# A change to a kernel

A Trainium2 kernel in Tile for eight cores. Each change is traced through the code before it is run; then its result is given, and at the end why.

## The inputs

From the reference program:

~~~python
D_MODEL = 1024
BATCH = 1
SEQ = 1024
DEPTH = 1
CHUNK = 64
Q_BLOCK = 128
PLE_DIM = 256
GDN_HEADS = 4
GDN_DK = 128
GDN_DV = 128
GDN_CONV = 4
MLA_HEADS = 4
MLA_NOPE = 128
MLA_ROPE = 64
MLA_V = 128
MLA_Q_LORA = 384
MLA_KV_LORA = 256
ROPE_THETA = 10000.0
D_FF = 2816
FFN_CONV = 3
ALPHA = (2.0 * DEPTH) ** 0.25
BETA = (8.0 * DEPTH) ** -0.25
NORM_EPS = 1e-6
GDN_QK = GDN_HEADS * GDN_DK
GDN_VW = GDN_HEADS * GDN_DV
D_IN = 2 * GDN_QK + 2 * GDN_VW + 2 * GDN_HEADS + MLA_Q_LORA + MLA_KV_LORA + MLA_ROPE
D_MIX = GDN_VW + MLA_HEADS * MLA_V
kernel_name = "hybrid_gdn_mla_convffn_deepnorm"
_drawn_inputs = setup_float32
def setup_float32(seed: int = 0) -> dict:
    key = jax.random.key(0)
    ks = jax.random.split(key, 24)
    f32 = jnp.float32
    L = DEPTH
    def nrm(k, shape, scale):
        return jax.random.normal(k, shape, f32) * scale
    dt = jnp.exp(jax.random.uniform(ks[5], (L, GDN_HEADS), f32, math.log(1e-3), math.log(1e-1)))
    return {
        "x": nrm(ks[0], (BATCH, SEQ, D_MODEL), 1.0),
        "p": nrm(ks[1], (L, BATCH, SEQ, PLE_DIM), 1.0),
        "w_in": nrm(ks[2], (L, D_MODEL, D_IN), D_MODEL ** -0.5),
        "gdn_conv_w": nrm(ks[3], (L, GDN_CONV, 2 * GDN_QK + GDN_VW), GDN_CONV ** -0.5),
        "gdn_a_log": jnp.log(jax.random.uniform(ks[4], (L, GDN_HEADS), f32, 1.0, 16.0)),
        "gdn_dt_bias": dt + jnp.log(-jnp.expm1(-dt)),
        "gdn_norm_g": 1.0 + nrm(ks[6], (L, GDN_DV), 0.02),
        "mla_q_norm_g": 1.0 + nrm(ks[7], (L, MLA_Q_LORA), 0.02),
        "mla_w_q_up": nrm(ks[8], (L, MLA_Q_LORA, MLA_HEADS * (MLA_NOPE + MLA_ROPE)), MLA_Q_LORA ** -0.5),
        "mla_kv_norm_g": 1.0 + nrm(ks[9], (L, MLA_KV_LORA), 0.02),
        "mla_w_kv_up": nrm(ks[10], (L, MLA_KV_LORA, MLA_HEADS * (MLA_NOPE + MLA_V)), MLA_KV_LORA ** -0.5),
        "w_out": nrm(ks[11], (L, D_MIX, D_MODEL), BETA * D_MIX ** -0.5),
        "ln1_g": 1.0 + nrm(ks[12], (L, D_MODEL), 0.02),
        "ln1_b": nrm(ks[13], (L, D_MODEL), 0.02),
        "ffn_w_up": nrm(ks[14], (L, D_MODEL, 2 * D_FF), D_MODEL ** -0.5),
        "ffn_conv_w": nrm(ks[15], (L, FFN_CONV, 2 * D_FF), FFN_CONV ** -0.5),
        "ffn_conv_b": nrm(ks[16], (L, 2 * D_FF), 0.01),
        "ffn_w_down": nrm(ks[17], (L, D_FF, D_MODEL), BETA * D_FF ** -0.5),
        "ple_w_gate": nrm(ks[18], (L, D_MODEL, D_MODEL), D_MODEL ** -0.5),
        "ple_b_gate": nrm(ks[19], (L, D_MODEL), 0.01),
        "ple_w_proj": nrm(ks[20], (L, PLE_DIM, D_MODEL), BETA * PLE_DIM ** -0.5),
        "ln2_g": 1.0 + nrm(ks[21], (L, D_MODEL), 0.02),
        "ln2_b": nrm(ks[22], (L, D_MODEL), 0.02),
    }
def setup_float32(seed=0):
    import zlib
    import numpy as np
    out = dict(_drawn_inputs(seed))
    spreads = {}
    factors = {'gdn_a_log': 2.87,
     'gdn_norm_g': 39.16,
     'mla_q_norm_g': 8.0,
     'mla_kv_norm_g': 8.0,
     'ln1_g': 2.844,
     'ln1_b': 2.722,
     'ffn_conv_b': 8.0,
     'ple_b_gate': 200.0,
     'ln2_g': 20.707,
     'ln2_b': 21.331}
    for name, (base, spread) in spreads.items():
        noise = np.random.default_rng([zlib.crc32(name.encode()), seed]).standard_normal(out[name].shape)
        drawn = base * np.exp(spread * noise) if base else spread * noise
        out[name] = __import__('jax').numpy.asarray(drawn.astype(out[name].dtype))
    for name, factor in factors.items():
        out[name] = (out[name] * factor).astype(out[name].dtype)
    return out
def setup_inputs():
    return {k: jnp.asarray(v).astype(jnp.bfloat16) for k, v in setup_float32(0).items()}
~~~

## The kernel

This version passes the check below. Parts that the changes do not touch are left out, as marked.

~~~python
import ml_dtypes
import numpy as np
import concourse.bass as bass
from concourse import mybir
from concourse.libnrt import PhysicalAddress, get_dma_mask_from_physical, logical_to_physical_core_id
F32 = mybir.dt.float32
BF = mybir.dt.bfloat16
ALU = mybir.AluOpType
ACT = mybir.ActivationFunctionType
AX = mybir.AxisListType
RG = [list(range(8))]
ALPHA = 2.0**0.25
EPS = 1e-6
BIG = 1e30
SC = 192.0**-0.5
DUMP = None
KB = 1024
def input_shard_spec():
    return {"p": (None, None, ("core_a", "core_b", "hbm"), None)}
def _bf(a):
    return np.ascontiguousarray(a).astype(ml_dtypes.bfloat16)
def _tables():
    i = np.arange(128)
    t, s = i[:, None], i[None, :]
    blk = lambda n: (t // n) == (s // n)
    mats = [np.eye(128)]
    mats.append((t <= s) * 1.0)
    mats.append(np.where(s >= t, 0.0, -BIG))
    mats.append((blk(8) & (s > t)) * 1.0)
    mats.append((blk(8) & (s < t)) * 1.0)
    for n in (8, 16, 32, 64):
        mats.append((blk(2 * n) & (t // n % 2 == 0) & (s // n % 2 == 1)) * -1.0)
    constb = _bf(np.concatenate(mats, 1))
    inv = 10000.0 ** (-np.arange(0, 64, 2, dtype=np.float64) / 64)
    ang = np.arange(1024)[:, None] * inv[None, :]
    cos, sin = np.cos(ang), np.sin(ang)
    ropet = np.concatenate([cos, sin], 1).astype(np.float32)
    ct = np.concatenate([cos, cos], 1).T.reshape(64, 8, 128).transpose(1, 0, 2)
    st = np.concatenate([-sin, sin], 1).T.reshape(64, 8, 128).transpose(1, 0, 2)
    ropef = np.concatenate([ct, st], 1).reshape(8 * 128, 128).astype(np.float32)
    key_chunk = np.arange(1024) // 64
    mk = np.zeros((8, 2, 1024))
    for c in range(8):
        for r in range(2):
            mk[c, r] = np.where(key_chunk <= 2 * c + r, 0.0, -BIG)
    ind = np.zeros((2, 4, 128))
    ind[0, :, :64] = 1
    ind[1, :, 64:] = 1
    sel = np.zeros((8, 128, 9))
    for c in range(8):
# ... lines 51 to 54 left out
class _Region:
    def __init__(self, pool, base, end):
        self.pool, self.at, self.end = pool, base, end
    def tile(self, shape, dtype, name, bufs=1):
        n = 4 if dtype == F32 else 2
        for d in shape[1:]:
            n *= d
        n = (n + 31) // 32 * 32
        off = self.at
        self.at += n * bufs
        assert self.at <= self.end, (name, self.at, self.end)
        return self.pool.tile(shape, dtype, name=name, offset=off, bufs=bufs), off
def kernel(tc, ins, outs):
    nc = tc.nc
    V, S, G, T = nc.vector, nc.scalar, nc.gpsimd, nc.tensor
    ins = {k: v[tuple(slice(None) for _ in v.shape)] for k, v in ins.items()}
    I = {k: v[0] for k, v in ins.items()}
# ... lines 72 to 74 left out
    def dump(name, ap):
        if DUMP is not None:
            DUMP(nc, name, ap)
    def mm(out, l, r, start, stop, **kw):
        return T.matmul(out, l, r, start=start, stop=stop, **kw)
    def bc(ap, axis, n):
        a = ap.unsqueeze(axis)
        sh = list(a.shape)
        sh[axis] = n
        return a.to_broadcast(sh)
    nosync = mybir.DependencyInfo(mybir.DependencyClass.NoSync, mybir.DependencyReason.DATA)
    def after(inst, prev):
        tc.add_manual_dep(inst.ins, prev.ins.name, nosync, reason="activation table order")
        return inst
    def last_send():
        return next(i.name for i in reversed(nc.cur_bb.bb.instructions) if type(i).__name__.startswith("InstRemoteDMABroadcast"))
    flat = lambda t: t[:].rearrange("p a b -> p (a b)")
    bulk = []
    def ld(dst, src, behind=None):
        i = nc.sync.dma_start(out=dst, in_=src)
        if behind is not None:
            tc.add_manual_dep(i.ins, behind, sync_dep, reason="leave the queue to the exchange")
        if len(bulk) >= 3:
            tc.add_manual_dep(i.ins, bulk[-3], sync_dep, reason="keep the queue short ahead of the exchanges")
        bulk.append(i.ins.name)
    with tc.sbuf_pool(name="sb", bufs=1) as pool, tc.psum_pool(name="psA", bufs=4) as psA, tc.psum_pool(
        name="psB", bufs=1
    ) as psB:
        def bankA():
            return psA.tile([128, 512], F32, name="bankA")
        def bankB():
            return psB.tile([128, 512], F32, name="bankB", bufs=4, offset=0)
        def tbankA():
            return psA.tile([128, 8, 128], BF, name="tbankA", tag="bankA")
        def tbankB():
            return psB.tile([128, 8, 128], BF, name="tbankB", tag="bankB", bufs=4, offset=0)
# ... lines 111 to 115 left out
        RA = _Region(pool, oA, oB)
        A = lambda shape, dt, name: RA.tile(shape, dt, name)[0]
        x_t = A([128, 1024], BF, "x_t")
        cb = A([128, 9, 128], BF, "cb")
        sel = A([128, 9], F32, "sel")
        colsE = A([128, 48], F32, "colsE")
# ... lines 122 to 127 left out
        eps_c = A([128, 1], F32, "eps_c")
        mhalf = A([128, 4], F32, "mhalf")
        fold = A([128, 64], BF, "fold")
        ident = cb[:, 0, :]
        Uinc = cb[:, 1, :]
        at = lambda shape, dt, name, off: pool.tile(shape, dt, name=name, offset=off)
        WUP = [128, 8, 2, 256]
# ... lines 135 to 144 left out
        def load_wup(j, off=None, behind=None):
            if off is not None:
                wup[j] = at(WUP, BF, f"wup{j}", off)
            for g in range(2):
                c0 = g * 2816 + j * 256
                ld(wup[j][:, :, g, :], I["ffn_w_up"][:, c0 : c0 + 256].rearrange("(k p) n -> p k n", p=128), behind)
        def load_wdn(j, behind=None):
            wdn[j] = at([128, 2, 1024], BF, f"wdn{j}", oE + (j + (j > 4)) * 4 * KB)
            ld(wdn[j][:], I["ffn_w_down"][j * 256 : (j + 1) * 256, :].rearrange("(k p) n -> p k n", p=128), behind)
        eG1, eG2, eM, eC = oE, oE + 31 * KB, oE + 54 * KB, oE + 86 * KB
        R1, R2, RM, RC = (
            _Region(pool, eG1, eG2),
            _Region(pool, eG2, eM),
# ... lines 158 to 160 left out
        G1 = lambda shape, dt, name, bufs=1: R1.tile(shape, dt, name, bufs)[0]
        G2 = lambda shape, dt, name, bufs=1: R2.tile(shape, dt, name, bufs)[0]
        M = lambda shape, dt, name, bufs=1: RM.tile(shape, dt, name, bufs)[0]
        C = lambda shape, dt, name, bufs=1: RC.tile(shape, dt, name, bufs)[0]
        Q4 = [128, 4, 128]
        V.memset(ones[:], 1.0)
        V.memset(eps_c[:], EPS)
        V.memset(mhalf[:], -0.5)
        i_set6a = S.preload_act_table_set("natural_log_exp_and_others")
        diag_, oDiag = RC.tile([128, 6144], BF, "diag")
# ... lines 171 to 173 left out
        halo, oHalo = RM.tile([3, 1024], BF, "halo")
        def load_win(tl, a, b, t0=0):
            ld(tl[:, :, t0 : t0 + b - a], I["w_in"][:, a:b].rearrange("(k p) n -> p k n", p=128))
# ... lines 177 to 183 left out
        KR = M([66, 1024], BF, "KR")
        nc.sync.dma_start(out=x_t[:], in_=I["x"][bass.ds(pid * 128, 128), :])
        nc.sync.dma_start(out=cb[:, 0, :], in_=constb_h[:, 0:128])
        nc.sync.dma_start(out=w_b8[:], in_=I["w_in"][:, 2048:2056].rearrange("(k p) n -> p k n", p=128))
        nc.sync.dma_start(out=rowsE[:], in_=I["gdn_conv_w"].rearrange("t (c f) -> (t c) f", f=128))
        nc.sync.dma_start(out=halo[:], in_=I["x"][bass.ds((pid * 128 + 1021) % 1024, 3), :])
        nc.sync.dma_start(out=sel[:], in_=sel_h[bass.ds(pid * 128, 128), :])
        load_win(w_k, 512, 1024)
        nc.sync.dma_start(out=cb[:, 1:9, :], in_=constb_h[:, 128:1152].rearrange("p (a b) -> p a b", b=128))
        load_win(w_v, 1024, 1536)
        load_win(w_ab, 2056, 2760)
# ... lines 195 to 198 left out
        G.dma_start(out=ad[:, 0, :], in_=ins["gdn_a_log"].to_broadcast([128, 4]))
        G.dma_start(out=ad[:, 1, :], in_=ins["gdn_dt_bias"].to_broadcast([128, 4]))
        G.dma_start(out=rowsF[0:3, :], in_=ins["mla_q_norm_g"].rearrange("o (c f) -> (o c) f", f=128))
        G.dma_start(out=rowsF[3:5, :], in_=ins["mla_kv_norm_g"].rearrange("o (c f) -> (o c) f", f=128))
        G.dma_start(out=rowsF[5:6, :], in_=ins["gdn_norm_g"])
        G.dma_start(out=rowsF[6:14, :], in_=ins["ln1_g"].rearrange("o (c f) -> (o c) f", f=128))
        G.dma_start(out=rowsF[14:22, :], in_=ins["ln1_b"].rearrange("o (c f) -> (o c) f", f=128))
# ... lines 206 to 208 left out
        w_pp, oPP = RM.tile([128, 2, 1024], BF, "w_pp")
# ... lines 210 to 216 left out
        def load_w_out(h, behind=None):
            ld(w_out[:, 4 * h : 4 * h + 4, :], I["w_out"][512 * h : 512 * h + 512, :].rearrange("(k p) n -> p k n", p=128), behind)
        def load_w_pg(h, behind=None):
            ld(w_pg[:, 4 * h : 4 * h + 4, :], I["ple_w_gate"][512 * h : 512 * h + 512, :].rearrange("(k p) n -> p k n", p=128), behind)
# ... lines 221 to 228 left out
        def warmup(n):
            warm = bankB()
            for _ in range(n):
                mm(warm[:, 0:128], ones[:], ones[:], True, True)
# ... lines 233 to 236 left out
        V.tensor_copy(xT[:, 0:4, 3:131], tb[:, 0:4, :])
        S.copy(xT[:, 4:8, 3:131], tb[:, 4:8, :])
        tc_ = tbankB()
        T.transpose(tc_[:, 0, 0:48], rowsE[:], cb[0:48, 0, 0:48])
        V.tensor_copy(colsE[:], tc_[:, 0, 0:48])
        th = tbankA()
        for k in range(8):
            T.transpose(th[:, k, 0:3], halo[:, k * 128 : (k + 1) * 128], cb[0:3, 0, 0:3])
        V.tensor_scalar(xT[:, :, 0:3], th[:, :, 0:3], sel[:, 8:9], None, ALU.mult)
        warmup(40)
        colsEb = C([128, 48], BF, "colsEb")
        V.tensor_copy(colsEb[:], colsE[:])
        def make_diag(base, eng):
            cw_ = colsEb[:].rearrange("p (j i) -> p i j", i=12)[:, base : base + 4, :]
            for d in range(4):
                eng.tensor_tensor(diag[:, base + d], bc(ident, 1, 4), bc(cw_[:, d, :], 2, 128), ALU.mult)
        make_diag(4, V)
        make_diag(8, G)
        make_diag(0, G)
        f512 = lambda name: pool.tile([128, 512], F32, name=name, tag="f512", offset=oF, bufs=3)
        oF = eG1 + 25 * KB
        def proj(base, wt, bank, grp, st):
            if grp[0] == 0:
                st["ps"] = bank()
            elif grp[0] == 3:
                st["ps"] = bank()
            ps = st["ps"]
            for d in grp:
                n = d % 3
# ... lines 266 to 269 left out
            if grp[-1] == 3:
                S.copy(pT[:, base + 3, :], ps[:, 0:131])
        def conv(base, bank, grp, st):
            if grp[0] == 0:
                st["cv"] = bank()
            cv = st["cv"]
            for d in grp:
                for j in range(4):
                    mm(cv[:, d * 128 : (d + 1) * 128], diag[:, base + d, j, :], pT[:, base + d, j : j + 128], j == 0, j == 3)
        def silu2_into(dst, src):
            t = f512("t")
            after(S.activation(t[:], src, ACT.Tanh, scale=0.5), i_set0)
            V.scalar_tensor_tensor(dst, t[:], 1.0, src, ALU.add, ALU.mult)
        kT = G1(Q4, BF, "kT")
        sk, sv, sq_ = {}, {}, {}
        ps_ab = bankB()
        for k in range(8):
            mm(ps_ab[:, 0:8], xT[:, k, 3:131], w_b8[:, k, :], k == 0, k == 7)
        ab = G1([128, 8], F32, "ab")
        V.tensor_tensor(ab[:, 0:4], ps_ab[:, 0:4], ad[:, 1, :], ALU.add)
        V.tensor_scalar(ab[:, 4:8], ps_ab[:, 4:8], -1.0, None, ALU.mult)
        nab = G1([128, 8], F32, "nab")
        V.scalar_tensor_tensor(nab[:], ab[:], -1.0, ab[:], ALU.mult, ALU.min)
        after(S.activation(nab[:], nab[:], ACT.Exp), i_set6a)
        S.activation(nab[:], nab[:], ACT.Ln, bias=1.0)
        sp = G1([128, 8], F32, "sp")
        V.scalar_tensor_tensor(sp[:], ab[:], 0.0, nab[:], ALU.max, ALU.add)
        ea = G1([128, 4], F32, "ea")
        i_ea = after(S.activation(ea[:], ad[:, 0, :], ACT.Exp), i_set6a)
        g = G1([128, 4], F32, "g")
        V.scalar_tensor_tensor(g[:], sp[:, 0:4], -1.0, ea[:], ALU.mult, ALU.mult)
        sb = G1([128, 4], F32, "sb")
        i_sb = S.activation(sb[:], sp[:, 4:8], ACT.Exp, scale=-0.5)
        ghl = G1([128, 2, 4], BF, "ghl")
        V.tensor_copy(ghl[:, 0, :], g[:])
        V.tensor_tensor(ghl[:, 1, :], g[:], ghl[:, 0, :], ALU.subtract)
        sbB = G1(Q4, BF, "sbB")
        V.tensor_copy(sbB[:], bc(sb[:], 2, 128))
        proj(4, w_k, bankA, (0, 1, 2), sk)
        proj(4, w_k, bankA, (3,), sk)
        gB = G1([128, 2, 4, 128], BF, "gB")
        ps_c = bankB()
        for n in range(2):
            mm(ps_c[:, 0:4], Uinc, ghl[:, n, :], n == 0, n == 1)
        for n in range(2):
            mm(ps_c[:, 4:8], ones[:], ghl[:, n, :], n == 0, n == 1)
        cc = G1([128, 8], F32, "cc")
        V.tensor_copy(cc[:], ps_c[:, 0:8])
        ngc = G1([128, 4], F32, "ngc")
        V.tensor_scalar(ngc[:], cc[:, 0:4], -1.0, None, ALU.mult)
        V.tensor_copy(gB[:].rearrange("p a b c -> p (a b) c"), bc(ghl[:].rearrange("p a b -> p (a b)"), 2, 128))
        ps_sb = bankB()
        for h in range(4):
# ... lines 323 to 328 left out
        for h in range(4):
            o = ps_rq[:, h * 128 : (h + 1) * 128]
            mm(o, gB[:, 0, h, :], Uinc, True, False)
            mm(o, gB[:, 1, h, :], Uinc, False, False)
            mm(o, ident, cb[:, 2, :], False, True)
        sq = G1(Q4, BF, "sq")
        V.tensor_tensor(sq[:], kT[:], kT[:], ALU.mult)
        proj(8, w_v, bankB, (0,), sv)
# ... lines 337 to 343 left out
        V.tensor_tensor(ksb[:], ps_sb[:], flat(kT), ALU.mult)
        kp = G2(Q4, BF, "kp")
        V.tensor_tensor(flat(kp), ksb[:], rk[:], ALU.mult)
        Eq = G2(Q4, BF, "Eq")
        for h in range(4):
            after(S.activation(Eq[:, h, :], ps_rq[:, h * 128 : (h + 1) * 128], ACT.Exp, bias=ngc[:, h : h + 1]), i_set6)
        ex = G2([128, 12], F32, "ex")
        kdl = G1([128, 4], F32, "kdl")
        V.tensor_tensor(kdl[:], cc[:, 4:8], cc[:, 0:4], ALU.subtract)
        after(S.activation(ex[:, 0:8], cc[:], ACT.Exp), i_set6)
        i_ex = after(S.activation(ex[:, 8:12], kdl[:], ACT.Exp), i_set6)
        i_set0 = after(S.preload_act_table_set("exp_and_others"), i_ex)
        sbh = G2([128, 4], F32, "sbh")
        V.tensor_scalar(sbh[:], sb[:], 0.5, None, ALU.mult)
        V.tensor_tensor(fold[:], ident[:, 0:64], ident[:, 64:128], ALU.add)
        proj(8, w_v, bankB, (1, 2), sv)
        tbe = tbankA()
        for h in range(4):
            T.transpose(tbe[:, h, :], Eq[:, h, :], ident)
        El8 = G1(Q4, BF, "El8")
        V.tensor_tensor(El8[:], tbe[:, 0:4, :], bc(cb[:, 4, :], 1, 4), ALU.mult)
        proj(8, w_v, bankB, (3,), sv)
        kvs = M([128, 640], BF, "kvs")
        G.memset(kvs[:, 512:640], 0.0)
        st = M([128, 8], F32, "st")
        kvf = M([128, 320], F32, "kvf")
        junk = M([128, 384], BF, "junk")
        rt = M([128, 4, 32], F32, "rt")
        kr = M([128, 64], BF, "kr")
        abq, oAbq = RM.tile([128, 384], F32, "abq")
        KV = at([128, 8, 640], BF, "KV", oD + 8192)
        pst = {}
        def f_lat(nm, a, b, c0, c1):
            if a == 0:
                pst[nm] = bankB()
            for k in range(a, b):
                mm(pst[nm][:, 0 : c1 - c0], xT[:, k, 3:131], w_ab[:, k, c0:c1], k == 0, k == 7)
        def f_kv():
            f_lat("kv", 6, 8, 384, 704)
            ps_kv = pst["kv"]
            V.tensor_copy(kvf[:, 256:320], ps_kv[:, 256:320])
            S.activation(junk[:, 0:256], ps_kv[:, 0:256], ACT.Square, accum_out=st[:, 0:1])
            G.tensor_scalar(st[:, 1:2], st[:, 0:1], 1.0 / 256, EPS, ALU.mult, ALU.add)
            G.tensor_tensor(st[:, 2:3], st[:, 1:2], mhalf[:, 0:1], ALU.pow)
            V.tensor_scalar(kvs[:, 0:256], ps_kv[:, 0:256], st[:, 2:3], None, ALU.mult)
            cos_, sin_ = ropet[:, 0:32], ropet[:, 32:64]
            G.tensor_tensor(rt[:, 0, :], kvf[:, 256:288], cos_, ALU.mult)
            G.tensor_tensor(rt[:, 1, :], kvf[:, 288:320], sin_, ALU.mult)
            G.tensor_tensor(rt[:, 2, :], kvf[:, 256:288], sin_, ALU.mult)
            G.tensor_tensor(rt[:, 3, :], kvf[:, 288:320], cos_, ALU.mult)
            G.tensor_tensor(kr[:, 0:32], rt[:, 0, :], rt[:, 1, :], ALU.subtract)
            G.tensor_tensor(kr[:, 32:64], rt[:, 2, :], rt[:, 3, :], ALU.add)
        def f_cq():
            f_lat("cq", 6, 8, 0, 384)
            ps_cq = pst["cq"]
            S.copy(abq[:], ps_cq[:, 0:384])
            rF = tbankB()
            T.transpose(rF[:, 0, 0:22], rowsF[:], cb[0:22, 0, 0:22])
            V.tensor_copy(colsF[:], rF[:, 0, 0:22])
        def f_tbl():
            tbl = tbankB()
            for l in range(2):
                T.transpose(tbl[:, l, :], kvs[:, l * 128 : (l + 1) * 128], ident)
            T.transpose(tbl[0:64, 2, :], kr[:], ident)
            V.tensor_copy(kvs[:, 256:512], tbl[:, 0:2, :].rearrange("p a b -> p (a b)"))
            V.tensor_copy(kvs[0:64, 512:640], tbl[0:64, 2, :])
            with tc.collective(replica_groups=RG, shared_outs=[KV[:]], sems=1) as c1:
                (r1,) = c1.sems
                c1.remote_dma_broadcast_einops(KV[:], kvs[:], remote_sem=r1, repeat="R p f -> S p R f")
                c1.wait_inc(r1, 16, acquire=[KV[:]])
        rhsu, oRhsu = R2.tile([128, 4, 256], BF, "rhsu")
        kdq = G2([128, 4, 256], BF, "kdq")
        vT = G2(Q4, BF, "vT")
        qT = G2(Q4, BF, "qT")
        base = G2([128, 4, 256], BF, "base")
        egr, oEgr = R2.tile(Q4, BF, "egr")
        qsq = G2(Q4, BF, "qsq")
        rq = G2([128, 4], F32, "rq")
        ptT = M([128, 2, 128], BF, "ptT")
        def f_tbk():
            tbk = tbankB()
            for h in range(4):
                T.transpose(tbk[:, h, :], kp[:, h, :], ident)
            V.tensor_tensor(rhsu[:, :, 0:128], tbk[:, 0:4, :], bc(ex[:, 0:4], 2, 128), ALU.mult)
            V.tensor_tensor(kdq[:, :, 0:128], tbk[:, 0:4, :], bc(ex[:, 8:12], 2, 128), ALU.mult)
        def f_r0():
            ps_r0 = bankA()
            for h in range(4):
                o = ps_r0[:, h * 128 : (h + 1) * 128]
                mm(o, gB[:, 0, h, :], Uinc, True, False)
                mm(o, gB[:, 1, h, :], Uinc, False, True)
            S.activation(flat(egr), ps_r0[:], ACT.Exp)
        G.tensor_tensor(base[:, :, 0:128], bc(ident, 1, 4), bc(ex[:, 4:8], 2, 128), ALU.mult)
        def f_tbv():
            tbv = tbankB()
            for h in range(4):
                T.transpose(tbv[:, h, :], vT[:, h, :], ident)
            V.tensor_tensor(rhsu[:, :, 128:256], tbv[:, 0:4, :], bc(sbh[:], 2, 128), ALU.mult)
        def f_qk():
            ps_qk = bankA()
            for h in range(4):
                mm(ps_qk[:, h * 128 : (h + 1) * 128], kp[:, h, :], qT[:, h, :], True, True)
            V.tensor_tensor(kdq[:, :, 128:256], ps_qk[:].rearrange("p (a b) -> p a b", b=128), Eq[:], ALU.mult)
        def f_qn():
            ps_qn = bankA()
            for h in range(4):
                mm(ps_qn[:, h : h + 1], qsq[:, h, :], ones[:, 0:1], True, True)
            V.tensor_scalar(rq[:], ps_qn[:, 0:4], 4.0 * EPS, 128.0, ALU.add, ALU.mult)
            G.tensor_tensor(rq[:], rq[:], mhalf[:], ALU.pow)
        cqh, oCqh = RM.tile([128, 384], BF, "cqh")
        cqT = M([128, 3, 128], BF, "cqT")
        wqs = M([128, 3, 4, 128], BF, "wqs")
        wkT = at([128, 8, 128], BF, "wkT", oHalo)
        qn = A(Q4, BF, "qn")
        rr = at(Q4, BF, "rr", oAbq)
        qa, oQA = RM.tile([128, 2, 4, 128], BF, "qa")
        mq = {}
        def f_cqT():
            S.activation(junk[:, 0:384], abq[:], ACT.Square, accum_out=st[:, 3:4])
            G.tensor_scalar(st[:, 4:5], st[:, 3:4], 1.0 / 384, EPS, ALU.mult, ALU.add)
            G.tensor_tensor(st[:, 5:6], st[:, 4:5], mhalf[:, 0:1], ALU.pow)
            V.tensor_scalar(cqh[:], abq[:], st[:, 5:6], None, ALU.mult)
            wv = w_qu[:].rearrange("p k (h f) -> p k h f", f=192)
            for k in range(3):
                G.tensor_copy(wqs[:, k, :, 0:64], wv[:, k, :, 128:192])
                G.tensor_copy(wqs[:, k, :, 64:96], wv[:, k, :, 160:192])
                G.tensor_copy(wqs[:, k, :, 96:128], wv[:, k, :, 128:160])
            tbq = tbankB()
            for k in range(3):
                T.transpose(tbq[:, k, :], cqh[:, k * 128 : (k + 1) * 128], ident)
            V.tensor_tensor(cqT[:], tbq[:, 0:3, :], bc(colsF[:, 0:3], 2, 128), ALU.mult)
        def f_wkT():
            tbw = tbankB()
            for h in range(4):
                for l in range(2):
                    T.transpose(tbw[:, h * 2 + l, :], w_kv[:, l, h * 256 : h * 256 + 128], ident)
            S.copy(wkT[:], tbw[:])
        def f_qnope():
            ps = bankB()
            for h in range(4):
                for k in range(3):
                    mm(ps[:, h * 128 : (h + 1) * 128], w_qu[:, k, h * 192 : h * 192 + 128], cqT[:, k, :], k == 0, k == 2)
            S.copy(flat(qn), ps[:])
        def f_qrope(i):
            ps = bankA()
            if i == 0:
                for h in range(4):
                    for k in range(3):
                        mm(ps[:, h * 128 : (h + 1) * 128], wqs[:, k, h, :], cqT[:, k, :], k == 0, k == 2)
                V.tensor_tensor(rr[:], ps[:].rearrange("p (a b) -> p a b", b=128), bc(ropef[:], 1, 4), ALU.mult)
            else:
                mm(ps[0:64, :], fold[:], flat(rr), True, True)
                S.copy(qr[0:64].rearrange("p a b -> p (a b)"), ps[0:64, :])
        def f_qa(l):
            ps = bankA()
            for h in range(4):
                mm(ps[:, h * 128 : (h + 1) * 128], wkT[:, h * 2 + l, :], qn[:, h, :], True, True)
            S.activation(qa[:, l].rearrange("p a b -> p (a b)"), ps[:], ACT.Copy, scale=colsF[:, 3 + l : 4 + l])
        ps_zt = {}
        def f_z(a, b):
            if a == 0:
                ps_zt["z"] = bankA()
            for k in range(a, b):
                mm(ps_zt["z"][:], xT[:, k, 3:131], w_z[:, k, :], k == 0, k == 7)
        def f_pp(n):
            if n == 0:
                tb = tbankA()
                for k in range(2):
                    T.transpose(tb[:, k, :], p_t[:, k * 128 : (k + 1) * 128], ident)
                V.tensor_copy(ptT[:], tb[:, 0:2, :])
                return
            ps = bankA()
            for k in range(2):
                mm(ps[:], ptT[:, k, :], w_pp[:, k, (n - 1) * 512 : n * 512], k == 0, k == 1)
            S.copy(pp[:, (n - 1) * 512 : n * 512], ps[:])
        def f_conv(base, g, st_, dst=None, bank=bankB):
            conv(base, bank, g, st_)
            if dst is not None:
                silu2_into(flat(dst), st_["cv"][:])
        def f_qdone():
            V.tensor_tensor(base[:, :, 128:256], qT[:], egr[:], ALU.mult)
            S.activation(flat(qsq), flat(qT), ACT.Square)
            f_qk()
        fills = [
            (960, lambda: f_lat("kv", 0, 3, 384, 704)),
            (960, lambda: f_lat("kv", 3, 6, 384, 704)),
            (640, f_kv),
            (1024, lambda: f_conv(8, (0, 1), sv)),
            (1024, lambda: f_conv(8, (2, 3), sv, vT)),
            (1152, lambda: f_lat("cq", 0, 3, 0, 384)),
            (1152, lambda: f_lat("cq", 3, 6, 0, 384)),
            (800, f_cq),
            (512, f_tbk),
            (384, f_tbl),
            (384, f_cqT),
            (512, f_tbv),
            (1024, f_wkT),
            (1536, f_qnope),
            (1536, lambda: f_qrope(0)),
            (1024, lambda: f_qa(0)),
            (512, lambda: f_qrope(1)),
            (1024, lambda: f_qa(1)),
            (1048, lambda: proj(0, w_q, bankA, (0,), sq_)),
            (1048, lambda: proj(0, w_q, bankA, (1,), sq_)),
            (1048, lambda: proj(0, w_q, bankA, (2,), sq_)),
            (1048, lambda: proj(0, w_q, bankA, (3,), sq_)),
            (1024, lambda: f_conv(0, (0, 1), sq_, None, bankA)),
            (1024, lambda: f_conv(0, (2, 3), sq_, qT, bankA)),
            (1024, f_r0),
            (1024, lambda: f_z(0, 2)),
            (1024, lambda: f_z(2, 4)),
            (1024, lambda: f_z(4, 6)),
            (1024, lambda: f_z(6, 8)),
        ]
        early = len(fills) - 18
        def piece(n=1):
            for _ in range(n):
                if fills:
                    fills.pop(0)[1]()
        owed = [0]
        def fillt(cols):
            owed[0] += cols
            while fills and owed[0] >= fills[0][0] // 2:
                c, fn = fills.pop(0)
                owed[0] -= c
                fn()
            if not fills:
                owed[0] = 0
        P2 = [128, 2, 128]
        fillt(1900)
        ps_g = [bankA(), bankA()]
        for h in range(4):
            mm(ps_g[h // 2][:, (h % 2) * 128 : (h % 2 + 1) * 128], kp[:, h, :], kp[:, h, :], True, True)
        fillt(1000)
        GT = G1(Q4, BF, "GT")
        oCT = R1.at
        CT = [G1(Q4, BF, f"CT{l}") for l in range(4)]
        oXX = R1.at
        R1.at += 2 * 2 * 1024
        oY = R1.at
        R1.at += 2 * 4 * 512
        oNN = R1.at
        R1.at += 2 * 2 * 1024 + 2 * 512
        assert R1.at <= oF, (R1.at - eG1)
        NN, W2, W4, XX = [None] * 2, [None] * 2, [None] * 2, [None] * 2
        def newXX(p):
            return pool.tile([128, 2, 2, 128], BF, name=f"XX{p}", tag=f"XX{p}", offset=oXX + p * 2048, bufs=2)
        def cp(p, dst, src):
            if p == 0:
                V.tensor_copy(dst, src)
            else:
                S.copy(dst, src)
        Y = [[at(P2, BF, f"Y{p}{l}", oY + (p * 4 + l) * 512) for l in range(4)] for p in range(2)]
        for p in range(2):
            for l in range(4):
                G.memset(Y[p][l][:], 0.0)
        f4 = lambda t: t[:].rearrange("p k h f -> p (k h f)")
        for p in range(2):
            hs_ = slice(2 * p, 2 * p + 2)
            pg3 = ps_g[p][:, 0:256].rearrange("p (a b) -> p a b", b=128)
            NN[p] = at([128, 2, 2, 128], BF, f"NN{p}", oNN + p * 1024)
            V.tensor_tensor(GT[:, hs_, :], pg3, Eq[:, hs_, :], ALU.mult)
            V.tensor_tensor(NN[p][:, 0], pg3, El8[:, hs_, :], ALU.mult)
            V.tensor_tensor(NN[p][:, 1], GT[:, hs_, :], bc(cb[:, 3, :], 1, 2), ALU.mult)
            for l in range(4):
                G.tensor_tensor(CT[l][:, hs_, :], GT[:, hs_, :], bc(cb[:, 5 + l, :], 1, 2), ALU.mult)
            XX[p] = newXX(p)
            V.tensor_tensor(
                XX[p][:].rearrange("p k h f -> p (k h) f"), bc(ident, 1, 4), NN[p][:].rearrange("p k h f -> p (k h) f"), ALU.subtract
            )
        def rg(ps, k, d):
            return ps[:, (k * 2 + d) * 128 : (k * 2 + d + 1) * 128]
        def apply(p, left, rt_):
            ps = bankA()
            mm(ps[:], ident, f4(left), True, False)
            for d in range(2):
                mm(rg(ps, 0, d), left[:, 1, d, :], rt_(d), False, False)
                mm(rg(ps, 1, d), rt_(d), left[:, 1, d, :], False, d == 1)
            nx = newXX(p)
            cp(p, f4(nx), ps[:])
            return nx
        for p in range(2):
            ps = bankA()
            for d in range(2):
                mm(rg(ps, 0, d), NN[p][:, 1, d, :], NN[p][:, 0, d, :], True, True)
                mm(rg(ps, 1, d), NN[p][:, 0, d, :], NN[p][:, 1, d, :], True, True)
            W2[p] = at([128, 2, 2, 128], BF, f"W2{p}", oNN + 2048 + p * 1024)
            cp(p, f4(W2[p]), ps[:])
            fillt(900)
        for p in range(2):
# ... lines 634 to 636 left out
            W4[p] = at(P2, BF, f"W4{p}", oNN + 4096 + p * 512)
            cp(p, flat(W4[p]), ps[:, 0:256])
            XX[p] = apply(p, XX[p], lambda d: W2[p][:, 0, d, :])
        fillt(900)
        for p in range(2):
            XX[p] = apply(p, XX[p], lambda d: W4[p][:, d, :])
        fillt(900)
        def blocks(ap, n, odd):
            v = ap.rearrange("p h (m e n) -> p h m e n", e=2, n=n)
            return v[:, :, :, odd, :]
        def blk1(ap, n, odd):
            return ap.rearrange("p (m e n) -> p m e n", e=2, n=n)[:, :, odd, :]
        for l in range(4):
            n = 8 << l
            pair = lambda t: t.rearrange("p (h m n) -> p h m n", h=2, n=n)
            for p in range(2):
                ps = bankA()
                for d in range(2):
                    mm(ps[:, d * 64 : (d + 1) * 64], CT[l][:, 2 * p + d, :], blk1(XX[p][:, 0, d, :], n, 0), True, True)
                cp(p, blocks(Y[p][l][:], n, 0), pair(ps[:, 0:128]))
            fillt(600)
            for p in range(2):
                ps = bankA()
                for kind in ((0, 1) if l < 3 else (1,)):
                    X = XX[p][:, kind]
                    o = ps[:, kind * 128 : kind * 128 + 128]
                    if p:
                        mm(o, ident, blocks(X, n, kind), True, False)
                    for d in range(2):
                        if kind == 0:
                            a, b = XX[p][:, 1, d, :], blk1(Y[p][l][:, d, :], n, 0)
                        else:
                            a, b = Y[p][l][:, d, :], blk1(XX[p][:, 1, d, :], n, 1)
                        mm(o[:, d * 64 : (d + 1) * 64], a, b, p == 0, p == 0 or d == 1)
                for kind in ((0, 1) if l < 3 else (1,)):
                    X = blocks(XX[p][:, kind], n, kind)
                    o = pair(ps[:, kind * 128 : kind * 128 + 128])
                    if p == 0:
                        V.tensor_tensor(X, o, X, ALU.add)
                    else:
                        S.copy(X, o)
            fillt(900)
        while any(fn is f_tbv for _, fn in fills):
            fills.pop(0)[1]()
        wn = G2(Q4, BF, "wn")
        uu = G2(Q4, BF, "uu")
        gz = G2(Q4, BF, "gz")
        for p in range(2):
            ps = bankA()
            for d in range(2):
                mm(ps[:, d * 256 : (d + 1) * 256], XX[p][:, 1, d, :], rhsu[:, 2 * p + d, :], True, True)
            pv = ps[:].rearrange("p (a b) -> p a b", b=256)
            V.tensor_scalar(wn[:, p * 2 : p * 2 + 2, :], pv[:, :, 0:128], -1.0, None, ALU.mult)
            S.copy(uu[:, p * 2 : p * 2 + 2, :], pv[:, :, 128:256])
        fillt(900)
        snd = at([128, 8, 192], BF, "snd", oD)
        CTt = G2(Q4, BF, "CTt")
        psa = bankA()
        for h in range(4):
# ... lines 696 to 703 left out
        V.tensor_copy(sv_[:, :, 0, 0:128], pa3)
        S.copy(sv_[:, :, 1, 0:128], pa3)
        V.tensor_copy(snd[:, :, 128:192], psb[:].rearrange("p (a b) -> p a b", b=64))
        AB, oAB = R2.tile([128, 8, 192], BF, "AB")
# ... lines 708 to 714 left out
        load_w_pg(1, t2)
        while len(fills) > early:
            piece()
        mid = tc.manual_schedule(engines={mybir.EngineType.DVE, mybir.EngineType.Activation})
# ... lines 719 to 721 left out
        PT = at([128, 4, 8, 128], BF, "PT", oXX)
# ... lines 723 to 725 left out
        def scan(n):
            ps = bankA()
            mm(ps[:, 0:64], AB[:, n, 0:128], Sall[:, n, :], True, True)
            return lambda: V.tensor_tensor(Sall[:, n + 1, :], ps[:, 0:64], AB[:, n, 128:192], ALU.add)
        def scores(h):
            sc = xsc[h] = psB.tile([128, 1024], F32, name=f"sc{h % 2}", offset=(h % 2) * 4096)
            for n in range(2):
                o = sc[:, n * 512 : (n + 1) * 512]
                for l in range(2):
                    mm(o, qa[:, l, h, :], KV[:, n * 4 : n * 4 + 4, 256 + l * 128 : 384 + l * 128], l == 0, False)
                mm(o, qr[:, h, :], KR[:, n * 512 : (n + 1) * 512], False, True)
        def smax(h):
            V.reduce_max(mx[:, h, 0:1], xsc[h][:], AX.X)
            V.tensor_scalar(mx[:, h, 1:2], mx[:, h, 0:1], -SC, None, ALU.mult)
        def sexp(h):
            S.activation(Ps[h], xsc[h][:], ACT.Exp, bias=mx[:, h, 1:2], scale=SC, accum_out=mx[:, h, 2:3])
        def snorm(h):
            V.reciprocal(mx[:, h, 3:4], mx[:, h, 2:3])
            V.tensor_scalar(Ps[h], Ps[h], mx[:, h, 3:4], None, ALU.mult)
        def trans(h):
            tb = xtr[h] = tbankA()
            for r in range(8):
                T.transpose(tb[:, r, :], Ps[h][:, r * 128 : (r + 1) * 128], ident)
        def tcopy(h, eng):
            eng(PT[:, h], xtr[h][:])
        def olat(h):
            ps = xol[h] = bankA()
            for l in range(2):
                for r in range(8):
                    mm(ps[:, l * 128 : (l + 1) * 128], KV[:, r, l * 128 : (l + 1) * 128], PT[:, h, r, :], r == 0, r == 7)
        def oscale(h):
            V.tensor_tensor(
                ol[:, h], xol[h][:, 0:256].rearrange("p (a b) -> p a b", b=128), bc(colsF[:, 3:5], 2, 128), ALU.mult
            )
        def wvup(h):
            ps = bankA()
            for l in range(2):
                mm(ps[:, 0:128], w_kv[:, l, h * 256 + 128 : h * 256 + 256], ol[:, h, l, :], l == 0, l == 1)
            S.copy(catT[:, 4 + h, :], ps[:, 0:128])
        V.tensor_copy(KR[0:64, :].rearrange("p (r f) -> p r f", f=128), KV[0:64, :, 512:640])
        G.memset(Sall[:, 0, :], 0.0)
# ... lines 767 to 774 left out
        for n in range(1, 7):
            add = scan(n)
            if n == 1:
                sexp(1)
# ... lines 779 to 782 left out
            else:
                piece()
            add()
            if n == 2:
                snorm(1)
            if n == 3:
                tcopy(0, S.copy)
        with tc.collective(replica_groups=RG, shared_outs=[Sin[:]], sems=1) as c3:
            (r3,) = c3.sems
# ... lines 792 to 810 left out
        oscale(1)
        while fills:
            piece()
        trans(2)
        V.tensor_tensor(base[:, :, 128:256], qT[:], egr[:], ALU.mult)
        snorm(3)
        tcopy(2, V.tensor_copy)
        S.activation(flat(qsq), flat(qT), ACT.Square)
        silu2_into(flat(gz), ps_zt["z"][:])
        f_qk()
# ... lines 821 to 823 left out
        for h in range(4):
            o = psc[:, h * 128 : (h + 1) * 128]
            mm(o, ident, base[:, h, 128:256], True, False)
            mm(o, wn[:, h, :], kdq[:, h, 128:256], False, True)
        S.copy(flat(CTt), psc[:])
        wvup(0)
        olat(2)
# ... lines 831 to 849 left out
        osq = f512("osq")
        S.activation(osq[:], ps_o[:], ACT.Square)
        oscale(2)
        wvup(1)
        olat(3)
        so = G2([128, 4, 4], F32, "so")
        V.tensor_tensor(so[:, 1, :], rq[:], rq[:], ALU.mult)
        V.tensor_reduce(so[:, 0, :], osq[:].rearrange("p (a b) -> p a b", b=128), AX.X, ALU.add)
        V.tensor_tensor(so[:, 0, :], so[:, 0, :], so[:, 1, :], ALU.mult)
        V.tensor_scalar(so[:, 1, :], so[:, 0, :], 1.0 / 128, EPS, ALU.mult, ALU.add)
        G.tensor_tensor(so[:, 2, :], so[:, 1, :], mhalf[:], ALU.pow)
        wvup(2)
        oscale(3)
        V.scalar_tensor_tensor(so[:, 3, :], so[:, 2, :], 0.5, rq[:], ALU.mult, ALU.mult)
        og = G2(Q4, BF, "og")
        for h in range(4):
            V.scalar_tensor_tensor(
# ... lines 867 to 874 left out
        def mix(ks):
            for n in range(2):
                for k in ks:
                    mm(pm[n][:], catT[:, k, :], w_out[:, k, n * 512 : (n + 1) * 512], k == 4, k == 3, skip_group_check=True)
        mix(range(4, 8))
        tb = tbankB()
        for n in range(2):
            T.transpose(tb[:, n, 0:88], rowsL[:, n, :], cb[0:88, 0, 0:88])
        mid.__exit__(None, None, None)
        lnbc = at([128, 2, 1024], BF, "lnbc", oE + 20 * KB)
# ... lines 885 to 888 left out
        RL = _Region(pool, oE + 48 * KB, eC)
        L = lambda shape, dt, name, bufs=1: RL.tile(shape, dt, name, bufs)[0]
        y1, oY1 = RL.tile([128, 1024], F32, "y1")
# ... lines 892 to 894 left out
        for n in range(2):
            sl = slice(n * 512, (n + 1) * 512)
            V.scalar_tensor_tensor(y1[:, sl], x_t[:, sl], ALPHA, pm[n][:], ALU.mult, ALU.add)
            V.bn_stats(bs[:, n, :], y1[:, sl])
        f_pp(0)
# ... lines 900 to 905 left out
        V.bn_aggr(mv[:, 0:2], bs[:].rearrange("p a b -> p (a b)"))
        G.tensor_tensor(mv[:, 2:3], mv[:, 1:2], eps_c[:], ALU.add)
        G.tensor_tensor(mv[:, 3:4], mv[:, 2:3], mhalf[:, 0:1], ALU.pow)
        xh = L([128, 1024], BF, "xh")
        for n in range(2):
# ... lines 911 to 916 left out
        for k in (0, 4, 1, 5, 2, 6, 3, 7):
            src = tbs[k // 4][:, k % 4, :]
            if k < 4:
                V.tensor_scalar(hW[:, k, 2:130], src, colsF[:, 6 + k : 7 + k], colsF[:, 14 + k : 15 + k], ALU.mult, ALU.add)
            else:
                i_ln1 = S.activation(hW[:, k, 2:130], src, ACT.Identity, scale=colsF[:, 6 + k : 7 + k], bias=colsF[:, 14 + k : 15 + k])
# ... lines 923 to 931 left out
        hm = L([128, 8, 16], F32, "hm")
        i_hm = V.tensor_tensor(hm[:], hr[:], bc(sel[:, 0:8], 2, 16), ALU.mult)
        load_wdn(3, i_hm.ins.name)
        load_wdn(4)
# ... lines 936 to 943 left out
        hx = L([128, 16], F32, "hx")
        V.tensor_reduce(hx[:], hm[:].rearrange("p r f -> p f r"), AX.X, ALU.add)
        i_halo = V.tensor_copy(hW[:, :, 0:2], hx[:].rearrange("p (a b) -> p a b", b=2))
        hh = L([128, 1024], F32, "hh")
# ... lines 948 to 950 left out
        tc.add_manual_dep(i_hh.ins, t4, nosync, reason="the halo goes first")
        G.tensor_tensor(hh[:], hh[:], lnbc[:, 1, :], ALU.add)
        for n in range(2):
            sl = slice(n * 512, (n + 1) * 512)
# ... lines 955 to 969 left out
        RL.at = oSg + 768
        def cw(tap, tl):
            i = tap * 44 + tl
            return colsL[:, i : i + 1]
        def cbias(tl):
            return colsL[:, 132 + tl : 133 + tl]
        order = list(range(22))
        seen = [0]
        def down(i, a, b):
            n, o = a // 512, a % 512
            mm(
                pd[n][:, o : o + b - a], aT[:, i, :], wdn[i // 2][:, i % 2, a:b], i == 0, i == 21, skip_group_check=True
            )
        for q_, i in enumerate(order):
            ps = bankA()
            us = [pool.tile([128, 128], F32, name=f"u{g_}", bufs=3, offset=oU + g_ * 1536) for g_ in range(2)]
            ubs = [pool.tile([128, 128], BF, name=f"ub{g_}", bufs=3, offset=oUb + g_ * 768) for g_ in range(2)]
# ... lines 987 to 995 left out
            for g_ in range(2):
                tl = g_ * 22 + i
                o = ps[:, g_ * 130 : (g_ + 1) * 130]
                S.activation(us[g_][:], o[:, 2:130], ACT.Identity, scale=cw(2, tl), bias=cbias(tl))
                V.scalar_tensor_tensor(us[g_][:], o[:, 1:129], cw(1, tl), us[g_][:], ALU.mult, ALU.add)
                i_ub = V.scalar_tensor_tensor(ubs[g_][:], o[:, 0:128], cw(0, tl), us[g_][:], ALU.mult, ALU.add)
            sg = pool.tile([128, 128], BF, name="sg", bufs=3, offset=oSg)
            after(S.activation(sg[:], ubs[0][:], ACT.Silu), i_set18b)
# ... lines 1004 to 1008 left out
            if q_ in (5, 8):
                n = (q_ - 5) // 3
                sl = slice(n * 512, (n + 1) * 512)
                after(G.tensor_scalar(th_[:, sl], th_[:, sl], 0.5, 0.5, ALU.mult, ALU.add), i_at)
                G.tensor_tensor(th_[:, sl], th_[:, sl], pp[:, sl], ALU.mult)
            if q_ in (12, 14):
                n = (q_ - 12) // 2
                sl = slice(n * 512, (n + 1) * 512)
                after(V.scalar_tensor_tensor(base2[:, sl], hh[:, sl], ALPHA, th_[:, sl], ALU.mult, ALU.add), i_ub)
        for i in range(4, 12):
            down(i, 512, 1024)
# ... lines 1020 to 1029 left out
        bs2 = L([128, 4, 6], F32, "bs2")
        V.tensor_tensor(y2[:, 0:512], pd[0][:], base2[:, 0:512], ALU.add)
        for n in range(4):
            sl = slice(n * 256, (n + 1) * 256)
            if n > 1:
                V.tensor_tensor(y2[:, sl], pd[1][:, (n - 2) * 256 : (n - 1) * 256], base2[:, sl], ALU.add)
            V.bn_stats(bs2[:, n, :], y2[:, sl])
        V.bn_aggr(mv[:, 0:2], bs2[:].rearrange("p a b -> p (a b)"))
        G.tensor_tensor(mv[:, 2:3], mv[:, 1:2], eps_c[:], ALU.add)
        G.tensor_tensor(mv[:, 3:4], mv[:, 2:3], mhalf[:, 0:1], ALU.pow)
        orow = outs[0][0].rearrange("(r p) n -> p r n", p=128)
# ... lines 1041 to 1066 left out
~~~

## The check

Each version is built for the chip and then run in the instruction-level simulator with its race detector on. The run must end, and the outputs must be finite and agree with the reference within bounds. A version can fail by a data race, a semaphore race, a deadlock, NaN or inf, wrong values, a read of memory that it has not written, or a refusal by the build. The simulator fills memory that was never written with NaN and refuses most reads of bytes that still belong to an earlier tile. Tile gives a tile its slot at its first write; tiles of one tag take their slots in the order in which the code first writes them, while other ready work may be reordered; a deadlock over slots is found when the kernel is built.

## Change 1, to the kernel above

~~~diff
--- before.py
+++ after.py
@@ -29,7 +29,7 @@
     mats.append((blk(8) & (s > t)) * 1.0)
     mats.append((blk(8) & (s < t)) * 1.0)
     for n in (8, 16, 32, 64):
-        mats.append((blk(2 * n) & (t // n % 2 == 0) & (s // n % 2 == 1)) * -1.0)
+        mats.append((blk(2 * n) & (t // n % 2 == 1) & (s // n % 2 == 0)) * -1.0)
     constb = _bf(np.concatenate(mats, 1))
     inv = 10000.0 ** (-np.arange(0, 64, 2, dtype=np.float64) / 64)
     ang = np.arange(1024)[:, None] * inv[None, :]
@@ -370,7 +370,6 @@
         junk = M([128, 384], BF, "junk")
         rt = M([128, 4, 32], F32, "rt")
         kr = M([128, 64], BF, "kr")
-        abq, oAbq = RM.tile([128, 384], F32, "abq")
         KV = at([128, 8, 640], BF, "KV", oD + 8192)
         pst = {}
         def f_lat(nm, a, b, c0, c1):
@@ -396,10 +395,13 @@
         def f_cq():
             f_lat("cq", 6, 8, 0, 384)
             ps_cq = pst["cq"]
-            S.copy(abq[:], ps_cq[:, 0:384])
+            S.activation(junk[:, 0:384], ps_cq[:, 0:384], ACT.Square, accum_out=st[:, 3:4])
+            G.tensor_scalar(st[:, 4:5], st[:, 3:4], 1.0 / 384, EPS, ALU.mult, ALU.add)
+            G.tensor_tensor(st[:, 5:6], st[:, 4:5], mhalf[:, 0:1], ALU.pow)
             rF = tbankB()
             T.transpose(rF[:, 0, 0:22], rowsF[:], cb[0:22, 0, 0:22])
             V.tensor_copy(colsF[:], rF[:, 0, 0:22])
+            V.tensor_scalar(cqh[:], ps_cq[:, 0:384], st[:, 5:6], None, ALU.mult)
         def f_tbl():
             tbl = tbankB()
             for l in range(2):
@@ -455,19 +457,16 @@
         wqs = M([128, 3, 4, 128], BF, "wqs")
         wkT = at([128, 8, 128], BF, "wkT", oHalo)
         qn = A(Q4, BF, "qn")
-        rr = at(Q4, BF, "rr", oAbq)
+        rr = M(Q4, BF, "rr")
         qa, oQA = RM.tile([128, 2, 4, 128], BF, "qa")
         mq = {}
-        def f_cqT():
-            S.activation(junk[:, 0:384], abq[:], ACT.Square, accum_out=st[:, 3:4])
-            G.tensor_scalar(st[:, 4:5], st[:, 3:4], 1.0 / 384, EPS, ALU.mult, ALU.add)
-            G.tensor_tensor(st[:, 5:6], st[:, 4:5], mhalf[:, 0:1], ALU.pow)
-            V.tensor_scalar(cqh[:], abq[:], st[:, 5:6], None, ALU.mult)
+        def f_wqs():
             wv = w_qu[:].rearrange("p k (h f) -> p k h f", f=192)
             for k in range(3):
                 G.tensor_copy(wqs[:, k, :, 0:64], wv[:, k, :, 128:192])
                 G.tensor_copy(wqs[:, k, :, 64:96], wv[:, k, :, 160:192])
                 G.tensor_copy(wqs[:, k, :, 96:128], wv[:, k, :, 128:160])
+        def f_cqT():
             tbq = tbankB()
             for k in range(3):
                 T.transpose(tbq[:, k, :], cqh[:, k * 128 : (k + 1) * 128], ident)
@@ -528,14 +527,15 @@
             (960, lambda: f_lat("kv", 0, 3, 384, 704)),
             (960, lambda: f_lat("kv", 3, 6, 384, 704)),
             (640, f_kv),
+            (0, f_wqs),
             (1024, lambda: f_conv(8, (0, 1), sv)),
             (1024, lambda: f_conv(8, (2, 3), sv, vT)),
             (1152, lambda: f_lat("cq", 0, 3, 0, 384)),
             (1152, lambda: f_lat("cq", 3, 6, 0, 384)),
             (800, f_cq),
             (512, f_tbk),
+            (384, f_cqT),
             (384, f_tbl),
-            (384, f_cqT),
             (512, f_tbv),
             (1024, f_wkT),
             (1536, f_qnope),
@@ -555,7 +555,7 @@
             (1024, lambda: f_z(4, 6)),
             (1024, lambda: f_z(6, 8)),
         ]
-        early = len(fills) - 18
+        early = 11
         def piece(n=1):
             for _ in range(n):
                 if fills:
@@ -577,7 +577,7 @@
         fillt(1000)
         GT = G1(Q4, BF, "GT")
         oCT = R1.at
-        CT = [G1(Q4, BF, f"CT{l}") for l in range(4)]
+        R1.at += 4096
         oXX = R1.at
         R1.at += 2 * 2 * 1024
         oY = R1.at
@@ -605,8 +605,6 @@
             V.tensor_tensor(GT[:, hs_, :], pg3, Eq[:, hs_, :], ALU.mult)
             V.tensor_tensor(NN[p][:, 0], pg3, El8[:, hs_, :], ALU.mult)
             V.tensor_tensor(NN[p][:, 1], GT[:, hs_, :], bc(cb[:, 3, :], 1, 2), ALU.mult)
-            for l in range(4):
-                G.tensor_tensor(CT[l][:, hs_, :], GT[:, hs_, :], bc(cb[:, 5 + l, :], 1, 2), ALU.mult)
             XX[p] = newXX(p)
             V.tensor_tensor(
                 XX[p][:].rearrange("p k h f -> p (k h) f"), bc(ident, 1, 4), NN[p][:].rearrange("p k h f -> p (k h) f"), ALU.subtract
@@ -652,8 +650,13 @@
             for p in range(2):
                 ps = bankA()
                 for d in range(2):
-                    mm(ps[:, d * 64 : (d + 1) * 64], CT[l][:, 2 * p + d, :], blk1(XX[p][:, 0, d, :], n, 0), True, True)
-                cp(p, blocks(Y[p][l][:], n, 0), pair(ps[:, 0:128]))
+                    mm(ps[:, d * 64 : (d + 1) * 64], GT[:, 2 * p + d, :], blk1(XX[p][:, 0, d, :], n, 0), True, True)
+                V.tensor_tensor(
+                    blocks(Y[p][l][:], n, 0),
+                    ps[:, 0:128].rearrange("p (h m n) -> p h m n", h=2, n=n),
+                    bc(blk1(cb[:, 5 + l, :], n, 0), 1, 2),
+                    ALU.mult,
+                )
             fillt(600)
             for p in range(2):
                 ps = bankA()
~~~

### Trace

**1. Hunks in order.**
- `_tables`: masks `cb[:,5..8]` change from (even row block, odd column block) to (odd row, even column).
- `abq` (RM, 1536 bytes) is removed.
- `f_cq`: statistics and `cqh` are now computed straight from `ps_cq`; touches `junk`, `st` columns 3 to 5, one bankB bank.
- `rr`: moved from the `oAbq` overlay to its own RM tile. `f_cqT` is split, and its `wqs` copies go into `f_wqs`.
- `fills`: `(0, f_wqs)` added, `f_cqT` placed before `f_tbl`; `early` becomes 11.
- `CT`: four R1 tiles become `R1.at += 4096`; the GPSIMD products are removed.
- Level loop: the matmul takes `GT`, and a VectorE multiply with the mask replaces `cp`.

**2. Mask algebra.** Do `GT` and the new mask give the same Y? A matmul gives `out[m,f] = sum_k lhsT[k,m] X[k,f]`. Before, `CT[k,m]` was -GT for k in an even n-block and m in the odd n-block of the same 2n-block. Now the sum runs over every k, and the product is multiplied by -1 only at m odd, f even, same 2n-block. These agree if `X[k,f]` is zero unless k and f share an n-block.

At l=0, n=8: `NN` is masked by `cb[:,3]` and `cb[:,4]`, both `blk(8)`, and W2, W4 and `apply` only multiply and add such matrices, so X is block diagonal at 8. With f in an even block, k is in that same even block, which is the old selection.

The update then adds to even columns of kind 0 `XX[p][:,1]` transposed times Y. Y has rows only in the odd block of the pair, so X becomes block diagonal at 16, the premise for l=1.

At l=2, n=32, the premise holds by the same update. At l=3, n=64, kind 0 carries the l=2 result, block diagonal at 64; f is in 0..63, kept m in 64..127. Summation is in fp32 PSUM and rounding to BF happens once, so negating after the sum changes nothing. The algebra holds.

**3. Unmasked products.** Could rejected entries be non-finite and survive a zero mask? `GT = pg3 * Eq`, and `Eq` is an Exp whose argument holds -BIG below the diagonal, hence 0 there and finite elsewhere. Zero times finite is zero. Odd columns of Y still come from `G.memset(Y[p][l][:], 0.0)`, and `kind == 1` uses all of Y as lhsT, so those zeros are needed and remain.

**4. Shapes and legality.** `blocks(Y,n,0)` is [128,2,64/n,n]: 2×8×8 at n=8, 2×2×32 at n=32, 2×1×64 at n=64. `ps[:,0:128]` rearranges to the same. `blk1(cb[:,5+l,:],n,0)` is [128,64/n,n], and `bc(...,1,2)` puts the head axis in front. Three free dims match what `V.tensor_tensor(X, o, X, ALU.add)` already uses in this loop. Inputs are one PSUM tensor and one SBUF tensor; the Trainium skill allows VectorE at most one tensor input from PSUM. The output is BF in SBUF. `cb` index 5+l is the l-th appended mask (0 eye, 1 Uinc, 2 causal, 3 and 4 blk8), loaded by the `cb[:,1:9,:]` DMA. `pair` is still defined for the second loop.

**5. GT lifetime and CT space.** `GT` is now read through l=3. Its tile lies before `oCT`, and the reservation is 4 × 1024 = 4096 bytes, exactly the old tiles, so `oXX`, `oY` and `oNN` stay put. `PT` at `oXX` is first written after the inversion, as are printed R1 overlays. No printed overlay takes GT's bytes during the loop.

**6. `f_cq`.** Is `cqh` bound when the closure runs? `f_cq` runs from `fillt`, after all definitions. Chain: ScalarE Square writes `st[:,3:4]`, GPSIMD writes 4 and 5, VectorE reads `ps_cq` with `st[:,5:6]`. Both engines read one bank, and the skill says read against read collides, but the VectorE read depends on GPSIMD, which depends on Square, so they are ordered. GPSIMD touches only `st` and `mhalf` in SBUF. `junk[:,0:384]` fits its 384 columns; its earlier write in `f_kv` is also by ScalarE and tracked.

Does holding `ps_cq` past `rF` lock the ring? bankB has 4 slots; in order come kv, cv, cq, rF, so `rF` can take the slot of a tile before kv, whose readers are earlier. VectorE copies `colsF` first, then waits for the power; neither needs a later VectorE instruction. The next bankB tiles are `tbk`, `tbq` and `tbl`, and `cqh` does not depend on any of them. No cycle.

**7. Order of fills.** Count: 30 entries now, of which the last 11 are four `proj`, two `f_conv(0)`, `f_r0`, four `f_z`. The old value was 29 - 18 = 11. The same pieces stay.

`fillt(1900)` runs two kv pieces: 1900-960=940, 940-960=-20. `fillt(1000)` gives 980, `f_kv` leaves 340, then the zero-cost `f_wqs` runs, and conv needs 512. `f_wqs` reads only `w_qu`, whose load is in a left-out line; `f_qnope` needs that load too, and the only left-out code between the new place and the old one printed is the few W4 lines, so a changed definition order is not shown. Its GPSIMD copies precede Y's memsets and wait only for a DMA.

`f_cqT` reads `cqh` and `colsF`, both written in `f_cq`; `wqs` is written before `f_qrope(0)`. `f_tbl` later in the list reads `kvs`, `kr` from `f_kv`. `f_tbv` still follows, so its loop still ends.

**8. Space.** RM falls by 1536 and rises by 1024 for `rr`, a net 512 less. `ptT`, `cqh`, `cqT`, `wqs` move down 1536, `qa` 512. `rr` is written by `f_qrope(0)` before `f_qrope(1)` reads it. Overlays using `oCqh` or `oQA`, and the L tiles over RM, are partly left out; a conflict with moved bytes cannot be formed from the printed lines.

**9. Weighing.** The riskiest new access is the unmasked `GT` product followed by the column mask; the block-diagonal X from step 2 closes it. The longer hold of `ps_cq` is closed by the ring order in step 6. What remains is residual doubt about left-out overlays at shifted RM offsets. The forecast is a pass.

Verdict before the run: it passes the check (chance of passing: 84 in 100).

### Result

The version passed the check.

## Why change 1 passed

A near version read memory that it had not written, or went out of bounds:

~~~text
concourse.bass_interp.WorkerFailure: Worker process crashed during simulation: 1 (exit code 1), 2 (exit code 1), 3 (exit code 1), 4 (exit code 1), 5 (exit code 1), 6 (exit code 1), 7 (exit code 1), 8 (exit code 1)
Worker 1 raised RuntimeError: Attempt to read data for sbuf tensor qa_494 (id: 90) accessed memory that's uninitialized
(The other workers' errors are in this exception's `raised`, and on stderr.)
~~~

From that version to this one:

~~~diff
--- before.py
+++ after.py
@@ -556,5 +556,5 @@
             (1024, lambda: f_z(6, 8)),
         ]
-        early = len(fills) - 18
+        early = 11
         def piece(n=1):
             for _ in range(n):
~~~

The easiest place to break is the count of pieces left after `while len(fills) > early:`. The change adds `(0, f_wqs)`, so `fills` grows from 29 entries to 30. The last 11 are four `proj`, two `f_conv(0, ...)`, `f_r0` and four `f_z`; the entry before them is `f_qa(1)`. With `early = 11` the first 19 entries, some already taken by `fillt`, have been issued when the loop ends, so the writes of both halves of `qa` come before the attention section.

The near version kept `early = len(fills) - 18`, which becomes 12. Its loop ends with 18 entries issued and leaves `f_qa(1)` for a later `piece()`. `scores` reads `qa[:, l, h, :]` for l = 0 and 1, so `qa[:, 1]` is read with no write before it in the code. The message names exactly that tensor: `qa_494`, "uninitialized". The calls of `scores` are all in left-out lines, but the printed `sexp(1)` at `n == 1` needs `scores(1)` before it, and the first `piece()` printed after the cut-off loop comes later, so the message does not say which call hit it but the order is borne out.

The deciding rule comes from the code: a fixed 18 counted from the front no longer ends at `f_qa(1)` once an entry is put ahead of it. The message confirms it.

On a chip. No chip run of this version is shown, and a pass in the simulator leaves that open.

The trace in hindsight. Step 7 decided it: it counts 30 entries, the last 11 and the old 29 - 18 = 11, which all recount. It did not follow what one more leftover would cost, namely a missing `f_qa(1)`, and step 9 ranked the unmasked `GT` product as the riskiest access instead. Step 2's block-diagonal argument, step 6's bankB order and step 8's 1536 - 1024 = 512 also recount. Steps 7 and 8 rested partly on left-out lines, for the `w_qu` load and the overlays at shifted RM offsets; in the simulator the pass settles both.

To carry over. When an entry is added to a list of deferred pieces, recount any cut-off derived from its length, and check that the piece at the cut is issued before the first read of what it writes.
